# A change to a kernel

A Trainium2 kernel in raw Bass. Each change is traced through the code before it is run; then its result is given, and at the end why.

## The inputs

From the reference program:

~~~python
D_MODEL = 1024
BATCH = 1
SEQ = 512
DEPTH = 1
DEC_BATCH = 8
DEC_SEQ = 4
PAST_LEN = 1024
PAGE_SIZE = 128
EPS = 1e-6
SSD_HEAD_DIM = 64
SSD_INNER = D_MODEL
SSD_HEADS = SSD_INNER // SSD_HEAD_DIM
SSD_GROUPS = 4
SSD_HPG = SSD_HEADS // SSD_GROUPS
SSD_STATE = 128
SSD_CONV = 4
SSD_CHUNK = 128
SSD_CONV_DIM = SSD_INNER + 2 * SSD_GROUPS * SSD_STATE
ATT_HEADS = 8
ATT_HEAD_DIM = 128
ATT_KV_HEADS = 2
ATT_GROUP = ATT_HEADS // ATT_KV_HEADS
IDX_HEADS = 8
IDX_DIM = 64
TOPK_MAX = 256
Q_BLOCK = 128
N_BUCKETS = 32
MAX_DISTANCE = 128
SC_WIDTH = D_MODEL
SC_KERNEL = 3
N_EXPERT_GROUPS = 4
EXPERTS_PER_GROUP = 8
N_EXPERTS = N_EXPERT_GROUPS * EXPERTS_PER_GROUP
EXPERT_FF = 256
TOP_K_EXPERTS = 2
N_IN = sum(IN_SIZES)
kernel_name = "hybrid_ssd_dsa_shortconv_hmoe_step"
F32 = jnp.float32
~~~

The reference program's inputs, by name, type and shape:

~~~text
x_prompt: float32 [1, 512, 1024]
x_sample: float32 [8, 4, 1024]
c_prompt: float32 [1, 1024]
c_sample: float32 [8, 1024]
cache_k: float32 [1, 80, 128, 2, 128]
cache_v: float32 [1, 80, 128, 2, 128]
cache_kidx: float32 [1, 80, 128, 64]
state_ssm: float32 [1, 8, 16, 64, 128]
state_ssm_conv: float32 [1, 8, 3, 2048]
state_sc_conv: float32 [1, 8, 2, 1024]
page_table: int32 [8, 8]
ada_w: float32 [1, 1024, 6144]
ada_b: float32 [1, 6144]
norm1_w: float32 [1, 1024]
norm2_w: float32 [1, 1024]
w_in: float32 [1, 1024, 11352]
ssm_conv_w: float32 [1, 4, 2048]
ssm_conv_b: float32 [1, 2048]
ssm_dt_bias: float32 [1, 16]
ssm_a_log: float32 [1, 16]
ssm_d: float32 [1, 16]
ssm_norm_w: float32 [1, 1024]
sc_conv_w: float32 [1, 3, 1024]
rel_bias: float32 [32, 8]
w_out_ssm: float32 [1, 1024, 1024]
w_out_att: float32 [1, 1024, 1024]
w_out_sc: float32 [1, 1024, 1024]
w_o: float32 [1, 1024, 1024]
router_group_w: float32 [1, 1024, 4]
router_expert_w: float32 [1, 1024, 32]
exp_w_gate: float32 [1, 32, 1024, 256]
exp_w_up: float32 [1, 32, 1024, 256]
exp_w_down: float32 [1, 32, 256, 1024]
final_norm_w: float32 [1024]
~~~

## The kernel

This version passes the check below. Parts that the changes do not touch are left out, as marked.

~~~python
from collections import defaultdict
from contextlib import ExitStack
import numpy as np
import concourse.bass as bass
from concourse import mybir
F32 = mybir.dt.float32
I32 = mybir.dt.int32
U32 = mybir.dt.uint32
ACT = mybir.ActivationFunctionType
ALU = mybir.AluOpType
AX = mybir.AxisListType.X
P = 128
D = 1024
DC = D // P
# ... lines 15 to 19 left out
HALF = NT // 2
# ... lines 21 to 25 left out
KEYS = PAST + NEW
# ... lines 27 to 50 left out
RING = 8
# ... lines 52 to 54 left out
T_KI = 16
T_QI = T_KI + 1
# ... lines 57 to 62 left out
T_O = T_MERGE + 32
T_END = T_O + 8
def place(n):
    return (n - T_O) % RING
# ... lines 67 to 115 left out
CONST_W = _at
# ... lines 117 to 124 left out
PARAM_W = _at
class Link:
    def __init__(self, eng, sem, counts):
        self.eng, self.sem, self.counts = eng, sem, counts
    def __call__(self, ins):
        ins.then_inc(self.sem, 1)
# ... lines 131 to 135 left out
    def at(self, start, *dims, parts=P, base=0):
        n = int(np.prod(dims))
        assert start + n <= self.size, (start, dims, self.size)
        v = self.t[base:base + parts, start:start + n]
        if len(dims) == 2:
            v = v.rearrange("p (a b) -> p a b", b=dims[1])
        if len(dims) == 3:
            v = v.rearrange("p (a b c) -> p a b c", b=dims[1], c=dims[2])
        return v
def build(nc, ins, outs):
    ctx = ExitStack()
    with ctx:
        in_use = []
        def sem(name):
            in_use.append(nc.alloc_semaphore(name=name))
            return in_use[-1]
# ... lines 152 to 159 left out
        A = Arena(ctx.enter_context(nc.sbuf_tensor("arena", [P, size], F32)), size)
# ... lines 161 to 164 left out
        a_const, a_param = take(CONST_W), take(PARAM_W)
        def const(name, parts=P):
            at, w = CONST_AT[name]
            return A.at(a_const + at, w, parts=parts)
# ... lines 169 to 178 left out
        a_ring = take(RING * 1024)
        ring = A.at(a_ring, RING, DC * P)
        a_h = take(DC * NT)
        hT = A.at(a_h, DC, NT)
        a_x = take(DC * NT)
        xT = A.at(a_x, DC, NT)
# ... lines 185 to 200 left out
        a_ss = take(KEYS)
        score_s = A.at(a_ss, KEYS, parts=NEW)
# ... lines 203 to 206 left out
        pair = [psum[:, 2 * i:2 * i + 2, 0:HALF] for i in range(4)]
        QUARTERS = tuple((NEW * j, NEW) for j in range(4))
        QUARTER = NT // 4
        def quarters(ap):
            return ap.rearrange("p (q n) -> p q n", q=4)
        def square_sum(pe, sq, c, bank):
            for q in range(4):
                mm = pe.matmul(psum[32 * q:32 * q + 32, bank, 0:QUARTER], lhsT=const("ones")[:, 0:32],
                               rhs=sq[:, c, q * QUARTER:(q + 1) * QUARTER], start=(c == 0), stop=(c == DC - 1))
            return mm
        def spread_quarters(pe, rows, bank):
            for q in range(4):
                lo = 32 * q
                mm = pe.matmul(psum[:, bank + q, 0:QUARTER],
                               lhsT=const("ident")[lo:lo + 32, lo:lo + 1].to_broadcast([32, P]),
                               rhs=rows[lo:lo + 32, :], start=True, stop=True)
            return mm
# ... lines 224 to 230 left out
        w_full = [sem(f"weights_loaded{i}") for i in range(RING)]
        w_used = sem("w_used")
        def load_tile(sp, n):
            if n >= RING:
                sp.wait_ge(w_used, n - RING + 1)
            sp.dma_start(ring[:, place(n), :], ins["weights"][n]).then_inc(w_full[n % RING], 16)
        def load_tiles(sp, a, b):
            b = min(b, T_END)
            while a < b and (a % RING or b - a < RING):
                load_tile(sp, a)
                a += 1
            if a < b:
                with sp.Fori(a // RING, b // RING) as r:
                    for s in range(RING):
                        if a > 0:
                            sp.wait_ge(w_used, r * RING + (s - RING + 1))
                        sp.dma_start(ring[:, place(s), :], ins["weights"][bass.ds(r * RING + s, 1)].rearrange(
# ... lines 248 to 255 stand in the diff
            for j in range(4):
                mm = pe.matmul(psum[32 * j:32 * j + 32, bank, :], lhsT=c_silu[:, 2 * j + c2, :],
                               rhs=ring[:, place(first + j), c2 * 512:c2 * 512 + 512],
                               start=(c2 == 0), stop=(c2 == 1))
            return mm
        def gain_of(dve, link, k, name):
            link(dve.tensor_scalar(gain[:, k], mods[:, 24 * k + 8:24 * k + 16, :], 1.0, None, ALU.add))
            link(dve.tensor_tensor(gain[:, k], gain[:, k],
                                   param(name).unsqueeze(2).to_broadcast([P, DC, NSEQ]), ALU.mult))
        def project(pe, n, out, act):
            for c in range(DC):
                for h in range(2):
                    mm = pe.matmul(out[:, h, :], lhsT=w_of(n, c), rhs=act[:, c, h * HALF:(h + 1) * HALF],
                                   start=(c == 0), stop=(c == DC - 1))
            return mm
        def block_of(act, k, h):
            return act[:, 4 * k:4 * k + 4, h * HALF:(h + 1) * HALF]
        def half_product(pe, out, w, x, added=False, more=False):
            for c in range(4):
                mm = pe.matmul(out, lhsT=w[:, c * P:c * P + P], rhs=x[:, c, :], start=(c == 0 and not added), stop=(c == 3),
                               skip_group_check=added or more)
            return mm
        def act_sums(dve, t, act, link):
            for out, a, b in ((t[0], block_of(act, 0, 1), block_of(act, 0, 0)), (t[1], block_of(act, 1, 1), t[0]),
                              (t[2], block_of(act, 1, 1), block_of(act, 0, 1)), (t[3], block_of(act, 1, 0), t[1])):
                link(dve.tensor_tensor(out, a, b, ALU.subtract))
        def tile_halves(n, order=(0, 1)):
            return [ring[:, place(n + i), 512 * k:512 * k + 512] for i in order for k in range(2)]
        def weight_sum(dve, n, sums, k, link, order=(0, 1)):
# ... lines 285 to 291 stand in the diff
        def block_step(dve, k, at, u, c, took):
            if k == 0:
                took(dve.tensor_copy(u[0], at))
            elif k == 1:
                took(dve.tensor_tensor(c[0], u[0], at, ALU.add))
            elif k == 2:
                took(dve.tensor_tensor(u[0], u[0], at, ALU.add))
            elif k == 3:
                took(dve.tensor_tensor(u[1], u[0], at, ALU.add))
            elif k == 4:
                took(dve.tensor_tensor(c[2], u[1], at, ALU.add))
            elif k == 5:
                dve.tensor_tensor(c[3], u[1], at, ALU.add)
                took(dve.tensor_tensor(u[0], u[0], at, ALU.add))
# ... lines 306 to 309 left out
        def seven_operands(n, sums, act, t, order=(0, 1)):
            a11, a12, _, a22 = tile_halves(n, order)
            return ((a11, block_of(act, 0, 0)), (a12, block_of(act, 1, 0)), (sums[:, 1], t[1]), (sums[:, 2], t[2]),
                    (a22, t[3]), (sums[:, 0], t[0]), (sums[:, 3], block_of(act, 1, 1)))
# ... lines 314 to 319 left out
        dte = A.at(a_s6b + 1016, 5, H_SSD)
        a_neg = A.at(a_s6b + 1096, H_SSD)
        sp_e = A.at(a_s6b + 1112, 5, H_SSD)
        cs_rows = const("future")
        cs_dram = nc.dram_tensor("cs_dram", [P, P], F32).ap()
        y_rows = nc.dram_tensor("y_rows", [2 * NT, D], F32).ap()
        s_in, s_x, s_csilu, s_modps, s_gain = (sem(n) for n in (
            "in_loaded", "x_loaded", "c_silu_ready", "mods_in_psum", "gain_ready"))
        s_sq, s_ss, s_std, s_xn, s_h, s_hs, v_link1 = (sem(n) for n in (
            "squares_ready", "square_sums", "std_ready", "x_normed", "h_prompt", "h_sample", "dve_link1"))
        s_par, s_rstd1, s_rs1 = sem("params_loaded"), sem("rstd_ready1"), sem("rstd_spread1")
        s_rel, s_relout, s_reld, s_near = (sem(n) for n in (
            "rel_in_psum", "rel_in_sbuf", "rel_in_dram", "near_loaded"))
        rel_sb = A.at(a_x, REL, parts=H_ATT)
# ... lines 334 to 340 stand in the diff
            eng.dma_start(dst, src).then_inc(s_out, 16)
            outs_written[0] += 16
        a_sq, a_rstd = a_q, a_q + DC * NT
        sqT, rstd = A.at(a_sq, DC, NT), A.at(a_rstd, QUARTER)
        s_pt, s_kidx, s_ev2, s_relu, s_acc, s_pl, s_qs = (sem(n) for n in (
            "page_table_loaded", "kidx_loaded", "att_tile_out", "relu_ready", "relu_used", "index_logits",
            "qs_ready"))
        s_prod2, s_took2, s_wsum2, s_asum2 = (sem(n) for n in (
            "half_products2", "products_read2", "weight_sums2", "act_sums2"))
        TWO = [(T_QI, qiT[:, 0:2, :]), (T_QI + 2, qiT[:, 2:4, :]), (T_K, kT)] + [
            (T_Q + 2 * j, qT[:, 2 * j:2 * j + 2, :]) for j in range(4)]
        def bank_of_two(w, k):
            return psum[:, (7 * w + k + 3) % 4, 0:HALF]
        s_wisel, s_wi, s_sl, s_srelu, s_sscore, s_scopy = (sem(n) for n in (
# ... lines 355 to 358 left out
        rb = A.at(a_tmp, 2, 512)
        rs = A.at(a_x + 4 * NT, 4, 512)
        a_in = a_tmp + 3264 + 3 * W_SC + 2 * (W_XB - 3)
        qs = A.at(a_in, NB // 2 * 32)
        wi_rows = A.at(a_in + 128, 2, NEW)
        narrowT = A.at(a_in + 192, NT, parts=24, base=64)
        IDX_UNITS = [(qt, h) for qt in range(1, QT) for h in range(H_IDX)]
        IDX_AT = [6 * (j // 2) + 4 * (j % 2) for j in range(9)]
        s_kiout = sem("index_keys_out")
        s_smps, s_smout, s_kidup = sem("small_turned"), sem("small_out"), sem("index_keys_twice")
        KC = [(0, 512), (512, 512), (1024, NEW)]
        ROWS_BANK, TURN_BANK = (6, 7, 4, 5), (6, 6, 7, 4)
        with nc.Block() as block:
            @block.sync
# ... lines 373 to 385 stand in the diff
                             ins["params"][:, first_params:PARAM_W]).then_inc(s_in, 16)
                load_tiles(sp, T_KI + 3, T_KI + RING)
            @block.scalar
            def _(act):
                act.wait_ge(s_par, 16)
                act.activation(c_silu[:, :, 0:NSEQ], param("c").rearrange("p (c n) -> p c n", n=NSEQ),
                               ACT.Silu).then_inc(s_csilu, 1)
                def rows_out(g):
                    act.wait_ge(w_used, 4 * g + 4)
                    act.activation(mrow1[:, g * 512:g * 512 + 512], psum[:, ROWS_BANK[g], :],
# ... lines 396 to 412 stand in the diff
                    act.activation(hT[:, c, 0:SEQ], sqT[:, c, 0:SEQ], ACT.Identity,
                                   bias=mods[:, c, 0:1], scale=gain[:, 0, c, 0:1]).then_inc(s_h, 1)
            @block.tensor
            def _(pe):
                pe.wait_ge(s_csilu, 1)
                pe.wait_ge(s_pad, 1)
                def turn_rows(g):
                    pe.wait_ge(s_mrow1, g + 1)
                    for n in range(4 * g, 4 * g + 4):
                        mm = pe.matmul(psum[:, TURN_BANK[g], n * NSEQ:(n + 1) * NSEQ],
                                       lhsT=mrow1[:, n * P:n * P + P],
                                       rhs=const("stack")[:, 0:NSEQ], start=True, stop=True)
                    return mm
                def rows_of_tiles(g, a=0, b=4):
                    for j in range(a, b):
                        tile_ready(pe, 4 * g + j)
                        for c2 in range(2):
                            mm = pe.matmul(psum[32 * j:32 * j + 32, ROWS_BANK[g], :], lhsT=c_silu[:, 2 * j + c2, :],
# ... lines 431 to 465 stand in the diff
                dve.memset(c_silu[:, :, NSEQ:32], 0.0).then_inc(s_pad, 1)
                dve.memset(eps_col, EPS).then_inc(s_eps, 1)
                def modulated(n, a, b, bank):
                    dve.wait_ge(s_modps, n)
                    link(dve.tensor_tensor(
                        mods[:, a:b, :], psum[:, bank, a * NSEQ:b * NSEQ].rearrange("p (m n) -> p m n", n=NSEQ),
                        param("ada_b")[:, a:b].unsqueeze(2).to_broadcast([P, b - a, NSEQ]), ALU.add))
                def gains(c):
                    link(dve.tensor_scalar(gain[:, 0, c:c + 4], mods[:, 8 + c:12 + c, :], 1.0, None, ALU.add))
                    dve.tensor_tensor(gain[:, 0, c:c + 4], gain[:, 0, c:c + 4],
                                      param("norm1")[:, c:c + 4].unsqueeze(2).to_broadcast([P, 4, NSEQ]),
                                      ALU.mult).then_inc(s_gain, 1)
                def x_normed(c):
                    dve.tensor_tensor(quarters(sqT[:, c, :]), quarters(xT[:, c, :]),
                                      psum[:, 0:4, 0:QUARTER], ALU.mult).then_inc(s_xn, 1)
                def sampled(c):
                    dve.wait_ge(s_gain, 1 + c // 4)
                    dve.wait_ge(s_xn, c + 1)
                    new = sqT[:, c, SEQ:NT].rearrange("p (b t) -> p b t", t=NS)
                    link(dve.tensor_tensor(new, new, gain[:, 0, c, 1:NSEQ].unsqueeze(2).to_broadcast(
                        [P, NB, NS]), ALU.mult))
# ... lines 487 to 505 stand in the diff
                sp.dma_start(page_tab[:], ins["page_table"]).then_inc(s_pt, 16)
                load_tiles(sp, T_KI + RING, T_Q)
                sp.wait_ge(s_ev2, 1)
                write(sp, outs["ki"], kiT[0:D_IDX, :])
                load_tiles(sp, T_Q, T_Z + RING)
                sp.wait_ge(s_took2, 7 * 3)
                write(sp, outs["k"], kT)
                sp.wait_ge(s_ev2, 4)
                write(sp, outs["v"][:, 0:4, :], v_tok[:, 0:4, :])
                write(sp, outs["v"][0:NEW, 4, :], v_tok[0:NEW, 4, :])
            @block.gpsimd
            def _(pool):
                pool.wait_ge(s_pt, 16)
                for a in range(2):
                  with pool.Fori(0, NB // 2) as b:
                    of_seq = [pool.value_load(page_tab[0:1, bass.ds(b * PAGES + (a * (NB // 2) * PAGES + j), 1)],
                                              min_val=0, max_val=POOL - 1) for j in range(PAGES)]
                    for j in range(PAGES):
                        pool.dma_start(
                            kidx[64 * a:64 * a + 64, bass.ds(b, 1), j * PAGE:(j + 1) * PAGE].rearrange(
                                "p a n -> p (a n)"),
                            ins["pages_i"][bass.ds(of_seq[j], 1)].rearrange("a p n -> (a p) n"),
                        ).then_inc(s_kidx, 16)
            @block.tensor
            def _(pe):
                def two_tiles(w, between=()):
# ... lines 532 to 546 stand in the diff
                            pe.wait_ge(s_ev2, 2 if i == 21 else 4)
                        if i >= 4:
                            pe.wait_ge(s_took2, i - 3)
                        mm = half_product(pe, bank_of_two(w, k), wv, x)
                        if k < 6:
                            mm.then_inc(s_prod2, 1)
                        else:
                            mm.then_inc(w_used, 2)
                        for at, j in between:
                            if at == k:
                                index_unit(j)
                two_tiles(0)
                pe.wait_ge(s_in, 16 * 3)
                pe.wait_ge(s_ev2, 1)
                pe.matmul(psum[0:H_ATT, 7, 0:REL], lhsT=param("rel_bias", 32), rhs=const("rel_cols", 32),
# ... lines 562 to 573 left out
                tile_ready(pe, T_V)
                tile_ready(pe, T_V + 1)
                for u in range(3):
# ... lines 577 to 579 left out
                    for i in range(2 * u, min(2 * u + 2, 5)):
                        m = P if i < 4 else NEW
                        for kv in range(KV):
                            for c in range(DC):
                                mm = pe.matmul(psum[0:m, bank + i % 2, kv * P:kv * P + P],
                                               lhsT=hT[:, c, P * i:P * i + m], rhs=w_of(T_V + kv, c),
# ... lines 586 to 588 left out
                mm.then_inc(w_used, 2)
# ... lines 590 to 607 left out
            def _(act):
                def out(src, dst):
                    return act.activation(dst, src, ACT.Copy)
                act.wait_ge(w_used, T_KI + 1)
                out(pair[3][0:D_IDX], halves(kiT[0:D_IDX, :])).then_inc(s_kiout, 1)
                out(pair[3][64:88], halves(narrowT)).then_inc(s_ev2, 1)
# ... lines 614 to 623 left out
                for u in range(3):
# ... lines 625 to 628 left out
                    else:
                        act.wait_ge(w_used, T_V + 2)
                        out(psum[0:NEW, b, 0:256], v_tok[0:NEW, 4, :]).then_inc(s_ev2, 1)
                for k, (qt, h) in enumerate(IDX_UNITS):
# ... lines 633 to 639 left out
            def _(dve):
                link = link_of(dve, v_link2)
                dve.sem_inc(s_acc, 1)
                sum_link, act_link, took = link_of(dve, s_wsum2), link_of(dve, s_asum2), link_of(dve, s_took2)
# ... lines 644 to 658 left out
                def two_blocks(w, between=()):
                    n, dst = TWO[w]
                    for k in range(7):
                        if k < 6:
                            dve.wait_ge(s_prod2, 6 * w + k + 1)
                        else:
                            dve.wait_ge(w_used, n + 2)
                        block_step(dve, k, bank_of_two(w, k), (part2[:, 0, :], part2[:, 1, :]), blocks_of(dst), took)
# ... lines 667 to 676 left out
                act_sums(dve, t_h2, hT, act_link)
# ... lines 678 to 771 left out
            def _(sp):
                load_tiles(sp, T_Z + RING, T_SHORT + RING)
# ... lines 774 to 776 left out
            def _(pool):
                sum_link = link_of(pool, s_wsum3)
                pool.wait_ge(s_in, 16 * 3)
# ... lines 780 to 809 left out
                for w in range(N_SEVEN):
                    if w < 2:
                        pool.wait_ge(w_used, TWO[5 + w][0] + 2)
                    elif HOME2 <= w < HOME2 + 2:
                        pool.wait_ge(s_scd, 8)
                    else:
                        pool.wait_ge(w_used, pair_done(w - 2))
# ... lines 817 to 833 left out
            def _(pe):
# ... lines 835 to 859 left out
                def modulation(g):
                    first = ada_tile(g)
                    for j in range(4):
                        tile_ready(pe, first + j)
# ... lines 864 to 869 left out
                    mm.then_inc(w_used, 4)
# ... lines 871 to 919 left out
                def two_main(w):
                    n = main_tile(2 * w)
                    a11, a12, _, a22 = tile_halves(n)
                    sums = sums_of(w)
                    between(2 * w)
                    tile_ready(pe, n)
                    pe.wait_ge(s_took3 if w else s_took2, 5 * w - 3 if w else 46)
                    half_product(pe, bank3(w, 0), a11, block_of(hT, 0, 0), more=True).then_inc(s_prod3, 1)
                    pe.wait_ge(s_wsum3, 4 * w + 2)
                    pe.wait_ge(s_first3 if w else s_took2, 2 * w if w else 47)
                    half_product(pe, bank3(w, 1), sums[:, 1], t_h2[1]).then_inc(s_prod3, 1)
                    pe.wait_ge(s_took3 if w else s_took2, 5 * w - 1 if w else 48)
                    half_product(pe, bank3(w, 2), sums[:, 0], t_h2[0], more=True).then_inc(s_prod3, 1)
                    pe.wait_ge(s_wsum3, 4 * w + 3)
                    pe.wait_ge(s_took3 if w else s_took2, 5 * w if w else 49)
                    half_product(pe, bank3(w, 3), sums[:, 2], t_h2[2]).then_inc(s_prod3, 1)
                    between(2 * w + 1)
                    pe.wait_ge(s_first3, 2 * w + 1)
                    half_product(pe, bank3(w, 0), a12, block_of(hT, 1, 0), added=True).then_inc(s_prod3, 1)
                    tile_ready(pe, n + 1)
                    pe.wait_ge(s_took3, 5 * w + 1)
                    half_product(pe, bank3(w, 1), a22, t_h2[3]).then_inc(s_prod3, 1)
                    pe.wait_ge(s_wsum3, 4 * w + 4)
                    pe.wait_ge(s_took3, 5 * w + 3)
                    half_product(pe, bank3(w, 2), sums[:, 3], block_of(hT, 1, 1), added=True).then_inc(w_used, 2)
# ... lines 945 to 952 left out
            def _(act):
# ... lines 954 to 999 left out
                for u in range(N_MAIN + 1):
# ... lines 1001 to 1023 left out
                    if u % 6 == 0 and u:
                        g = u // 6 - 1
                        act.wait_ge(w_used, ada_tile(g) + 4)
# ... lines 1027 to 1060 left out
            def _(dve):
# ... lines 1062 to 1080 left out
                def top_round(rows):
                    for i, s in rows:
                        dve.max(best8[0:s.shape[0], i, :], s).then_inc(s_top, 1)
                    for n, (i, s) in enumerate(rows):
# ... lines 1085 to 1121 left out
                def modulation_out(g):
                    dve.wait_ge(s_mturn, g + 1)
                    at = T_KI + 4 * g
# ... lines 1125 to 1172 left out
                def read_seven(w):
                    u0, _ = parts_of(w)
                    dve.wait_ge(w_used, pair_done(w))
# ... lines 1176 to 1250 left out
            def eight_pages(eng, k, u, q, of_seq, landed):
                src = ins["pages_k" if u % 8 < 4 else "pages_v"]
# ... lines 1253 to 1261 left out
            def _(sp):
                sp.wait_ge(s_scd, 8)
                sp.wait_ge(w_used, pair_done(N_SEVEN - 2))
# ... lines 1265 to 1267 left out
            def _(pool):
                first = [page_numbers(pool, k, 0, 0) for k in range(2)]
                pool.wait_ge(s_scd, 8)
                for k in range(2):
                    pool.wait_ge(w_used, pair_done(N_SEVEN - 2 + k))
# ... lines 1273 to 1275 left out
            def _(pe):
# ... lines 1277 to 1281 left out
                def short_half(j):
# ... lines 1283 to 1285 left out
                    for k, bank, act_of in ((0, 5, yc), (1, 7 if j else 3, hT)):
                        n = T_SHORT + 2 * m + k
                        tile_ready(pe, n)
# ... lines 1289 to 1293 left out
                        for c in range(DC):
                            mm = pe.matmul(psum[:, bank, 0:HALF], lhsT=w_of(n, c),
                                           rhs=act_of[:, c, h * HALF:(h + 1) * HALF],
                                           start=(c == 0), stop=(c == DC - 1))
                        mm.then_inc(w_used if h else s_shps, 1)
                def small_sums():
# ... lines 1300 to 1303 left out
                    for i in range(5):
                        m = P if i < 4 else NEW
                        for k, (whole, new) in enumerate((("upto", "upto_new"), ("after", "after_new"))):
# ... lines 1307 to 1373 left out
            def _(act):
                def sigmoid(j):
                    m = j // 2
                    if j % 2:
                        act.wait_ge(w_used, T_SHORT + j + 1)
# ... lines 1379 to 1383 left out
                    if j % 2:
                        load_tile(act, T_SHORT + RING + j - 1)
                        load_tile(act, T_SHORT + RING + j)
# ... lines 1387 to 1476 left out
        retire([*w_full, w_used, s_out, *s_shout])
# ... lines 1478 to 1574 left out
        b2seq = A.at(a_const + CONST_AT["rel_cols"][0], 36, parts=NSEQ)
        seq_sel = A.at(a_const + CONST_AT["rel_cols"][0] + 36, NEW, parts=NSEQ)
# ... lines 1577 to 1579 left out
        def pairs_of(e):
            return pair[2], pair[3]
# ... lines 1582 to 1586 left out
        ad7 = [A.at(a_const + CONST_AT["future"][0], 256, parts=NEW), A.at(a_csilu, 256, parts=NEW)]
        with nc.Block() as block:
            @block.gpsimd
            def _(pool):
# ... lines 1591 to 1604 left out
                for k, (i, g) in enumerate(C_UNITS):
                    if i == 0:
                        continue
# ... lines 1608 to 1615 left out
            def _(sp):
# ... lines 1617 to 1619 left out
                def states_in(b):
                    sp.dma_start(states[:, b:b + 2, :], ins["state"].rearrange("n (b d) -> n b d", b=NB)[:, b:b + 2, :]
# ... lines 1622 to 1634 left out
                for i in range(4):
                    load_tile(sp, T_MERGE + RING + 2 * i)
                    load_tile(sp, T_MERGE + RING + 2 * i + 1)
# ... lines 1638 to 1644 left out
            def _(act):
# ... lines 1646 to 1652 left out
                for k, (i, g) in enumerate(C_UNITS):
# ... lines 1654 to 1693 left out
                for a, bank in enumerate((4, 6)):
# ... lines 1695 to 1712 left out
            def _(pe):
                def early_half(k):
                    assert k < N_HALF
                    n, act_of = T_MERGE + k // 2, (A.at(a_q, 8, NT), hT)[k // 2 % 2]
                    tile_ready(pe, n)
                    if k >= 2:
                        pe.wait_ge(s_earlyout, k - 1)
                    for c in range(DC):
                        mm = pe.matmul(psum[:, (2, 7)[k % 2], 0:HALF], lhsT=w_of(n, c),
# ... lines 1722 to 1724 left out
                    if k % 2:
                        pe.wait_ge(s_early, k + 1)
                        pe.sem_inc(w_used, 1)
# ... lines 1728 to 1963 left out
            def _(dve):
# ... lines 1965 to 1998 left out
                for q, (a, gp) in enumerate(ROUNDS7):
# ... lines 2000 to 2015 left out
            def _(sp):
# ... lines 2017 to 2019 left out
                load_tiles(sp, T_MERGE + 2 * RING, T_END)
            @block.scalar
            def _(act):
                def sigmoid(e):
                    act.wait_ge(w_used, T_MERGE + 2 * (EARLY + e) + 2)
# ... lines 2025 to 2040 left out
            def _(pe):
# ... lines 2042 to 2075 left out
                def late_tile(e, k):
                    u = T_MERGE + 2 * (EARLY + e) + k
                    tile_ready(pe, u)
                    if e:
                        pe.wait_ge(s_sig if k else s_pd, e)
                    project(pe, u, pairs_of(e)[k], (A.at(a_q, 8, NT), hT)[k]).then_inc(w_used, 1)
# ... lines 2082 to 2093 left out
                for w in range(N_SEVEN):
                    n = T_SEVEN + 2 * w
                    act_of, t = ((hT, t_h), (zT, t_z))[w % 2]
                    for k, (wv, x) in enumerate(seven_operands(n, wsum[:, w % 2], act_of, t)):
                        if k == 0:
                            tile_ready(pe, n)
# ... lines 2100 to 2108 left out
                        if k == 4:
                            tile_ready(pe, n + 1)
# ... lines 2111 to 2117 left out
                        mm = half_product(pe, psum[:, (7 * w + k) % 8, 0:HALF], wv, x)
                        if k < 6:
                            mm.then_inc(s_prod, 1)
                    mm.then_inc(w_used, 2)
            @block.vector
            def _(dve):
                link = link_of(dve, v_link8)
                sum_link, act_link, took = link_of(dve, s_wsum), link_of(dve, s_asum), link_of(dve, s_took)
                def seven_blocks(w, dst):
# ... lines 2127 to 2129 left out
                    for k in range(7):
                        if k < 6:
                            dve.wait_ge(s_prod, 6 * w + k + 1)
                        else:
                            dve.wait_ge(w_used, n + 2)
# ... lines 2135 to 2172 left out
                act_sums(dve, t_h, hT, act_link)
# ... lines 2174 to 2181 left out
                for w in range(N_SEVEN):
                    if w % 2 == 0:
                        seven_blocks(w, sgw)
                        continue
# ... lines 2186 to 2191 left out
                    if w == 3:
                        act_link(dve.tensor_tensor(t_m[0], block_of(merged, 0, 1), block_of(merged, 0, 0), ALU.subtract))
# ... lines 2194 to 2221 left out
            order = [("gate_up", 0, q) for q in range(4)]
            for p in range(1, NP):
                if p == NP - 1:
                    order += [("down", p - 1, h) for h in range(2)]
                order += [("gate_up", p, q) for q in range(4)]
                if p < NP - 1:
                    order += [("down", p - 1, h) for h in range(2)]
            order += [("down", NP - 1, h) for h in range(2)]
            block_of_part = {part: at for at, part in enumerate(order)}
            assert len(order) == len(block_of_part) == BLOCKS
            def gate_up_block(p, q):
                return block_of_part["gate_up", p, q]
            def down_block(p, h):
                return block_of_part["down", p, h]
# ... lines 2236 to 2242 stand in the diff
                return [i for i in range(BLOCKS) if i not in alone and at not in alone
                        and i // 2 % (SLOTS // 2) == at // 2 % (SLOTS // 2)]
            def loaded_by(at):
                if at in alone:
                    return 16, alone_from[at] + 16
                return 16 * len(sharing(at)), 16 * sum(i <= at // 2 * 2 + 1 for i in sharing(at))
            a_e = a_q + 8192
            xg_all = A.at(a_e, XG, D)
            xg = [xg_all[:, i, :] for i in range(XG)]
            xgT = A.at(a_e + 2048, DC * P)
            yst = A.at(a_e + 3072, D)
            actb = A.at(a_e + 4096, 2, FF)
            actT = A.at(a_e + 4608, 2, 2 * P)
            sil = A.at(a_e + 5120, 2, FF)
# ... lines 2257 to 2307 left out
            tok_slot = [A.at(a_gain + P * i, P) for i in range(3)] + [A.at(a_const + CONST_AT["rel_cols"][0] + P * i, P) for i in range(2)]
            slot_tok = A.at(a_const + CONST_AT["future"][0], NT)
# ... lines 2310 to 2314 left out
            new11 = hT[:, :, SEQ:NT]
            assert T_END - T_O == RING
            sums_o = [wsum[:, 0], A.at(a_xb + DC * NT, 4, 512), A.at(a_ring, 4, 512), A.at(a_xb + DC * NT, 4, 512)]
            h2_rows = nc.dram_tensor("h2_rows", [NT, D], F32).ap()
            def keep_busy(pe, bank, *widths):
                for n in widths:
                    pe.matmul(psum[:, bank, 0:n], lhsT=const("ident"), rhs=xT[:, 0, 0:n], start=True, stop=True)
            @block.sync
            def _(sp):
                sp.dma_start(xT, ins["x"]).then_inc(s_x10, 16)
            @block.tensor
            def _(pe):
                for v in range(4):
                    n = T_O + 2 * v
                    for k, (wv, x) in enumerate(seven_operands(n, sums_o[v], merged, t_m, SWAPPED)):
                        j = 7 * v + k
                        if k == 0:
                            tile_ready(pe, n + 1)
# ... lines 2333 to 2344 left out
                        if k == 4:
                            tile_ready(pe, n)
# ... lines 2347 to 2350 left out
                        mm = half_product(pe, psum[:, (j + 4) % 8, 0:HALF], wv, x)
                        if k < 6:
                            mm.then_inc(s_prod, 1)
                    mm.then_inc(w_used, 2)
                    if v == 0:
                        pe.wait_ge(w_used, T_O + 2)
                        pe.sem_inc(s_room, 1)
            @block.vector
            def _(dve):
# ... lines 2360 to 2362 left out
                def residual(m, src):
                    gate, dst, new = mods[:, 16 + m, :], xT[:, m, 0:SEQ], xT[:, m, SEQ:NT]
# ... lines 2365 to 2368 left out
                def scaled_new(a, b):
                    dve.tensor_tensor(new11[:, a:b].rearrange("p c (b t) -> p c b t", t=NS),
                                      xT[:, a:b, SEQ:NT].rearrange("p c (b t) -> p c b t", t=NS),
                                      gain[:, 1, a:b, 1:NSEQ].unsqueeze(3).to_broadcast([P, b - a, NB, NS]),
                                      ALU.mult).then_inc(s_xn, 1)
                for out, a, b in ((t_m[1], block_of(merged, 1, 1), t_m[0]),
                                  (t_m[2], block_of(merged, 1, 1), block_of(merged, 0, 1)),
                                  (t_m[3], block_of(merged, 1, 0), t_m[1])):
                    act_link(dve.tensor_tensor(out, a, b, ALU.subtract))
                for v in range(4):
                    n = T_O + 2 * v
                    for k in range(7):
                        if k < 6:
                            dve.wait_ge(s_prod, 6 * (N_SEVEN + v) + k + 1)
                        else:
                            dve.wait_ge(w_used, n + 2)
# ... lines 2385 to 2395 left out
                dve.tensor_scalar(hT[:, 7, 0:SEQ], xT[:, 7, 0:SEQ], gain[:, 1, 7, 0:1], None,
# ... lines 2397 to 2404 left out
            def _(act):
                act.activation(small[:, 0, 0:1], eps_col[:, 0:1], ACT.Sqrt)
                for c in range(DC):
# ... lines 2408 to 2410 left out
                    act.activation(sq11[:, c % 4, :], xT[:, c, :], ACT.Square).then_inc(s_sq11, 1)
                    if c < DC - 1:
                        act.activation(hT[:, c, 0:SEQ], xT[:, c, 0:SEQ], ACT.Identity,
# ... lines 2414 to 2419 left out
                def rows_out(i):
                    m = P if i < 4 else NEW
                    act.wait_ge(s_row_ps, i + 1)
                    b = 4 - 4 * (i % 2)
                    row = rows11[0:m, i, :]
                    src = psum[0:m, b:b + 2, :]
                    out = row.rearrange("p (a n) -> p a n", n=512)
                    if i < 4:
                        act.activation(out, src, ACT.Identity, scale=rcol[:, i:i + 1]).then_inc(s_row_sb, 1)
                    else:
                        act.activation(out, src, ACT.Copy).then_inc(s_row_sb, 1)
                    if i < 4 and i % 2:
                        act.wait_ge(s_row_sb, i + 1)
                        act.dma_start(h2_rows[(i - 1) * P:(i + 1) * P, :].rearrange("(i p) n -> p i n", p=P),
                                      rows11[:, i - 1:i + 1, :]).then_inc(s_h2w[i // 2], 16)
                    if i == 4:
                        act.wait_ge(s_row_sb, i + 1)
                        act.dma_start(h2_rows[SEQ:NT, :], row).then_inc(s_h2w[2], 16)
                act.wait_ge(s_rcol, 1)
                for i in range(NR):
                    rows_out(i)
# ... lines 2441 to 2445 left out
            def _(pe):
                def logits(c):
                    for g, n in ((0, 256), (1, 256 + NEW)):
                        mm = pe.matmul(psum[64 * g:64 * g + 36, 0, 0:n], lhsT=router[:, c, :],
                                       rhs=hT[:, c, 256 * g:256 * g + n], start=(c == 0), stop=(c == DC - 1))
# ... lines 2451 to 2476 left out
                def turn_rows(i):
                    m = P if i < 4 else NEW
                    if i >= 2:
                        pe.wait_ge(s_row_sb, i - 1)
                    if i == 4:
                        pe.wait_ge(s_hs11, 2)
                    b = 4 - 4 * (i % 2)
                    for c in range(DC):
                        mm = pe.transpose(psum[0:m, b + c // 4, (c % 4) * P:(c % 4) * P + P],
                                          hT[:, c, i * P:i * P + m], const("ident"))
                    mm.then_inc(s_row_ps, 1)
                for i in range(NR):
                    turn_rows(i)
# ... lines 2490 to 2581 left out
            def _(sp):
# ... lines 2583 to 2586 left out
                def block_in(r, at):
# ... lines 2588 to 2595 left out
                    src = ins["w_gu"][4 * p + i] if kind == "gate_up" else ins["w_down"][2 * p + i]
                    sp.dma_start(blk[slot], src).then_inc(signal_of(at), 16)
                trips = sp.to_reg(1)
                with sp.Fori(0, trips) as r:
                    for at in range(BLOCKS):
# ... lines 2601 to 2604 left out
                        if at in (10, 11):
                            sp.wait_ge(w_used, T_O + 2 * (at - 8))
                        if at == 12:
                            sp.wait_ge(w_used, T_END)
# ... lines 2609 to 2765 left out
            def _(dve):
# ... lines 2767 to 2814 left out
                def weights(n):
# ... lines 2816 to 2844 left out
                weights(1)
# ... lines 2846 to 2850 left out
                with dve.Fori(0, rounds(dve)) as r:
# ... lines 2852 to 2875 left out
                    weights(r + 2)
# ... lines 2877 to 2921 left out
            def _(pe):
# ... lines 2923 to 2944 left out
                def turn_rows(i):
                    if i == 3:
                        pe.wait_ge(s_pool13, 1)
                    else:
                        pe.wait_ge(s_yc, 1 + ADDED.index(i))
                    m = P if i < 4 else NEW
                    for c in range(DC):
                        mm = pe.matmul(turned(c, i), lhsT=yr[0:m, i, c * P:c * P + P], rhs=const("ident", m)[:, 0:m],
                                       start=False, stop=(i % 2 == 1 or i == 4), is_transpose=True,
                                       skip_group_check=True)
                        if i == 3 and c % 2:
                            mm.then_inc(s_pe13, 1)
                    if i in (1, 4):
                        mm.then_inc(s_pe13, 1)
                last_pair(pe, 0, 4, DC)
                turn_rows(0)
                last_pair_new()
                turn_rows(1)
                turn_rows(4)
# ... lines 2964 to 2967 left out
                turn_rows(2)
                turn_rows(3)
# ... lines 2970 to 2984 left out
            def _(act):
                def scaled(h, chunks):
                    for c in chunks:
                        act.activation(scaled_x(h, c), xT[:, c, PART[h][0]:PART[h][0] + 4 * PART[h][1]], ACT.Identity,
# ... lines 2989 to 2999 left out
                for c in range(DC):
                    act.wait_ge(s_yres, YRES[0, c])
                    act.activation(sq13[:, c, 0:256], xT[:, c, 0:256], ACT.Square).then_inc(s_sq13, 1)
# ... lines 3003 to 3006 left out
                for c in range(DC):
# ... lines 3008 to 3010 left out
                    act.activation(sq13[:, c, 256:NT], xT[:, c, 256:NT], ACT.Square).then_inc(s_sq13, 1)
# ... lines 3012 to 3015 left out
            def _(dve):
# ... lines 3017 to 3022 left out
                def residual(half, a, b):
                    for c in range(a, b):
                        dve.wait_ge(s_pe13, 1 if half == 0 else 3 + c // 2)
                        dst = xT[:, c, 256 * half:256 * half + 256]
# ... lines 3027 to 3033 left out
                def final(h, a, b):
                    dve.wait_ge(s_std13, 2 * h + 2)
                    for c in range(a, b):
                        if c not in POOLS[h]:
                            dve.scalar_tensor_tensor(part_quarters(sq13[:, c, :], h), part_quarters(xT[:, c, :], h),
# ... lines 3039 to 3059 left out
            def _(pool):
# ... lines 3061 to 3064 left out
                pool.tensor_tensor(xT[:, :, SEQ:NT], xT[:, :, SEQ:NT], tmp13, ALU.add).then_inc(s_pool13, 1)
# ... lines 3066 to 3071 left out
def inputs_of(x_prompt, x_sample, c_prompt, c_sample, cache_k, cache_v, cache_kidx, state_ssm, state_ssm_conv,
# ... lines 3073 to 3093 left out
    main = np.concatenate([main.reshape(8, 6, P, D), ada[T_KI:].reshape(8, 4, P, D)], 1).reshape(80, P, D)
    stream = [ada[:T_KI], tiles(narrow), cut(O_QI, 512),
# ... lines 3096 to 3100 left out
    weights = np.concatenate(stream, 0)
    assert weights.shape[0] == T_END
# ... lines 3103 to 3131 left out
    arrays = {"weights": weights, "params": params, "consts": np.concatenate(list(shape_constants().values()), 1),
# ... lines 3133 to 3137 left out
def launch(nc, arrays):
    ins = {k: nc.dram_tensor(f"in_{k}", a.shape, mybir.dt.from_np(a.dtype), kind="ExternalInput").ap()
           for k, a in arrays.items()}
    outs = {k: nc.dram_tensor(f"out_{k}", s, F32, kind="ExternalOutput").ap() for k, s in OUTS.items()}
    build(nc, ins, outs)
# ... lines 3143 to 3165 left out
~~~

## The check

Each version is built for the chip and then run in the instruction-level simulator with its race detector on. The run must end, and the outputs must be finite and agree with the reference within bounds. A version can fail by a data race, a semaphore race, a deadlock, NaN or inf, wrong values, a read of memory that it has not written, or a refusal by the build. The simulator fills memory that was never written with NaN and refuses most reads of bytes that still belong to an earlier tile. The race detector takes semaphore waits and drains, with what follows from them, as order. Queue order serves between TensorE's matmuls and transposes, except in the row-tile case below; on another engine it does not order a compute instruction's write after an earlier compute instruction's read, whatever the distance. It also counts as data races, when nothing orders them, two engines on one PSUM bank and 32-partition quadrant, reads included; two matmuls from different row tiles of one tiling mode into one bank and quadrant; and two Pool instructions in which different Q7 cores both read or both write the same 16 partitions, the cores being counted from each operand's start partition. A wait on an engine's compute instruction covers its earlier compute instructions. Most reads of SBUF or PSUM bytes last written under another tensor's name are refused, padding included.

## Change 1, to the kernel above

~~~diff
--- before.py
+++ after.py
@@ -248,8 +248,10 @@
                             "a p n -> (a p) n")).then_inc(w_full[s], 16)
                 for n in range(b // RING * RING, b):
                     load_tile(sp, n)
+        def full_count(n):
+            return 16 * (n // RING + 1 - (n > T_KI and n % RING == T_KI % RING))
         def tile_ready(pe, n):
-            pe.wait_ge(w_full[n % RING], 16 * (n // RING + 1))
+            pe.wait_ge(w_full[n % RING], full_count(n))
         def w_of(n, c, a=0, b=P):
             return ring[:, place(n), c * P + a:c * P + b]
         def modulation_half(pe, first, bank, c2):
@@ -285,7 +287,7 @@
             a11, a12, a21, a22 = tile_halves(n, order)
             if k == 0:
                 for i in (n, n + 1):
-                    dve.wait_ge(w_full[i % RING], 16 * (i // RING + 1))
+                    dve.wait_ge(w_full[i % RING], full_count(i))
             a, b, op = ((a21, a22, ALU.add), (sums[:, 0], a11, ALU.subtract), (a11, a21, ALU.subtract),
                         (a12, sums[:, 1], ALU.subtract))[k]
             link(dve.tensor_tensor(sums[:, k], a, b, op))
@@ -334,7 +336,8 @@
         near = A.at(a_xb, H_ATT, 2 * P)
         s_eps, s_mrow1 = sem("eps_ready"), sem("modulation_rows1")
         mrow1 = A.at(a_tmp, T_KI * P)
-        s_pad = sem("c_silu_padded")
+        s_pad, s_kiw = sem("c_silu_padded"), sem("key_tile_loaded")
+        ki_w = A.at(a_ss, DC * P)
         s_out = sem("out_written")
         outs_written = [0]
         def write(eng, dst, src):
@@ -373,13 +376,14 @@
             def _(sp):
                 first_params, first_consts = PARAM_AT["norm2"][0], CONST_AT["upto"][0]
                 sp.dma_start(A.at(a_param, first_params), ins["params"][:, 0:first_params]).then_inc(s_par, 16)
-                for n in range(4):
+                sp.dma_start(A.at(a_const, first_consts), ins["consts"][:, 0:first_consts]).then_inc(s_in, 16)
+                sp.dma_start(xT, ins["x"]).then_inc(s_x, 16)
+                for n in range(12):
                     load_tile(sp, n)
-                sp.dma_start(A.at(a_const, first_consts), ins["consts"][:, 0:first_consts]).then_inc(s_in, 16)
-                for n in range(4, RING):
+                sp.dma_start(ki_w, ins["weights"][T_KI]).then_inc(s_kiw, 16)
+                for n in range(12, T_KI):
                     load_tile(sp, n)
-                sp.dma_start(xT, ins["x"]).then_inc(s_x, 16)
-                load_tiles(sp, RING, T_KI + 3)
+                load_tiles(sp, T_KI + 1, T_KI + 3)
                 sp.dma_start(A.at(a_const + first_consts, CONST_W - first_consts),
                              ins["consts"][:, first_consts:CONST_W]).then_inc(s_in, 16)
                 sp.dma_start(A.at(a_param + first_params, PARAM_W - first_params),
@@ -396,17 +400,17 @@
                                    ACT.Copy).then_inc(s_mrow1, 1)
                 act.wait_ge(s_eps, 1)
                 act.activation(rstd[:, 0:1], eps_col[:, 0:1], ACT.Sqrt)
-                rows_out(0)
-                rows_out(1)
                 act.wait_ge(s_x, 16)
                 for c in range(DC):
                     act.activation(sqT[:, c, :], xT[:, c, :], ACT.Square).then_inc(s_sq, 1)
                 act.wait_ge(s_ss, 1)
                 act.activation(rstd, psum[:, 0, 0:QUARTER], ACT.Sqrt, bias=eps_col[:, 0:1],
                                scale=1.0 / D).then_inc(s_std, 1)
+                rows_out(0)
+                rows_out(1)
                 rows_out(2)
                 for c in range(DC):
-                    if c == 2:
+                    if c == 4:
                         rows_out(3)
                     act.wait_ge(s_gain, 1 + c // 4)
                     act.wait_ge(s_xn, c + 1)
@@ -431,35 +435,35 @@
                                            rhs=ring[:, place(4 * g + j), c2 * 512:c2 * 512 + 512],
                                            start=(c2 == 0), stop=(c2 == 1))
                         mm.then_inc(w_used, 1)
-                rows_of_tiles(0)
-                rows_of_tiles(1)
-                pe.wait_ge(s_in, 16)
-                pe.wait_ge(s_mrow1, 2)
-                turn_rows(0)
-                turn_rows(1).then_inc(s_modps, 1)
-                for c in range(DC):
-                    pe.wait_ge(s_sq, c + 1)
-                    mm = square_sum(pe, sqT, c, 0)
-                    if c in (4, 6):
-                        rows_of_tiles(2, c // 2 - 2, c // 2 - 1)
-                mm.then_inc(s_ss, 1)
-                rows_of_tiles(2, 2, 4)
-                turn_rows(2).then_inc(s_modps, 1)
-                pe.wait_ge(s_rstd1, 1)
-                spread_quarters(pe, rstd, 0).then_inc(s_rs1, 1)
-                rows_of_tiles(3)
                 def first_tile(a, b):
                     for c in range(a, b):
                         pe.wait_ge(s_h, c + 1)
                         pe.wait_ge(s_hs, c + 1)
                         for h in range(2):
-                            mm = pe.matmul(pair[3][:, h, :], lhsT=w_of(T_KI, c), rhs=hT[:, c, h * HALF:(h + 1) * HALF],
+                            mm = pe.matmul(pair[3][:, h, :], lhsT=ki_w[:, c * P:c * P + P], rhs=hT[:, c, h * HALF:(h + 1) * HALF],
                                            start=(c == 0), stop=(c == DC - 1))
                     return mm
-                tile_ready(pe, T_KI)
-                first_tile(0, 1)
+                pe.wait_ge(s_in, 16)
+                for c in range(DC):
+                    pe.wait_ge(s_sq, c + 1)
+                    mm = square_sum(pe, sqT, c, 0)
+                mm.then_inc(s_ss, 1)
+                rows_of_tiles(0)
+                pe.wait_ge(s_rstd1, 1)
+                spread_quarters(pe, rstd, 0).then_inc(s_rs1, 1)
+                rows_of_tiles(1)
+                turn_rows(0)
+                turn_rows(1).then_inc(s_modps, 1)
+                rows_of_tiles(2)
+                turn_rows(2).then_inc(s_modps, 1)
+                pe.wait_ge(s_kiw, 16)
+                first_tile(0, 2)
+                rows_of_tiles(3)
+                first_tile(2, 4)
                 turn_rows(3).then_inc(s_modps, 1)
-                first_tile(1, DC).then_inc(w_used, 1)
+                tile_ready(pe, T_KI + 1)
+                half_product(pe, bank_of_two(0, 0), tile_halves(T_KI + 1)[0], block_of(hT, 0, 0)).then_inc(s_prod2, 1)
+                first_tile(4, DC).then_inc(w_used, 1)
             @block.vector
             def _(dve):
                 link = link_of(dve, v_link1)
@@ -487,19 +491,19 @@
                     dve.tensor_tensor(hT[:, c, SEQ:NT].rearrange("p (b t) -> p b t", t=NS), new,
                                       mods[:, c, 1:NSEQ].unsqueeze(2).to_broadcast([P, NB, NS]),
                                       ALU.add).then_inc(s_hs, 1)
-                modulated(1, 0, 8, 6)
                 dve.wait_ge(s_std, 1)
                 dve.reciprocal(rstd, rstd).then_inc(s_rstd1, 1)
+                dve.wait_ge(s_rs1, 1)
+                for c in range(DC):
+                    x_normed(c)
+                modulated(1, 0, 8, 6)
                 modulated(2, 8, 12, 7)
                 gains(0)
-                dve.wait_ge(s_rs1, 1)
                 for c in range(4):
-                    x_normed(c)
                     sampled(c)
                 modulated(3, 12, 16, 4)
                 gains(4)
                 for c in range(4, DC):
-                    x_normed(c)
                     sampled(c)
             @block.sync
             def _(sp):
@@ -532,15 +536,19 @@
                     n = TWO[w][0]
                     for k, (wv, x) in enumerate(seven_operands(n, wsum2[:, w % 2], hT, t_h2)):
                         i = 7 * w + k
+                        if i == 0:
+                            continue
                         if k == 0:
                             tile_ready(pe, n)
                         if k == 2:
                             pe.wait_ge(s_wsum2, 4 * w + 2)
-                            pe.wait_ge(s_asum2, 4)
+                            pe.wait_ge(s_asum2, 2)
                         if k == 3:
                             pe.wait_ge(s_wsum2, 4 * w + 3)
+                            pe.wait_ge(s_asum2, 3)
                         if k == 4:
                             tile_ready(pe, n + 1)
+                            pe.wait_ge(s_asum2, 4)
                         if k == 6:
                             pe.wait_ge(s_wsum2, 4 * w + 4)
                         if i in (21, 23):
@@ -2236,7 +2244,7 @@
             def loads_of(slot):
                 return -(-(BLOCKS - slot) // SLOTS)
             alone = {at: w_full[i] for i, at in enumerate((BLOCKS - 5, BLOCKS - 3, BLOCKS - 1))}
-            alone_from = {at: 16 * -(-(T_END - i) // RING) for i, at in enumerate(alone)}
+            alone_from = {at: 16 * (-(-(T_END - i) // RING) - (i == T_KI % RING)) for i, at in enumerate(alone)}
             def signal_of(at):
                 return alone[at] if at in alone else blk_full[at // 2 % (SLOTS // 2)]
             def sharing(at):
~~~

### Trace

1. The hunks, in order:
 - `full_count` counts one load fewer on `w_full[0]` for tiles after 16. It feeds `tile_ready` and `weight_sum`.
 - New semaphore `s_kiw` and view `ki_w = A.at(a_ss, DC * P)`.
 - sync: params, consts, x, tiles 0..11, `ki_w`, tiles 12..15, then 17 and 18.
 - scalar: squares and `rstd` come before `rows_out(0)` and `rows_out(1)`; `rows_out(3)` moves to c == 4.
 - tensor: square sums (bank 0) come first, then rows and turns (banks 6, 7, 4, 5) interleaved with `first_tile` (banks 6, 7). The first half product (bank 3) moves ahead of `first_tile(4, DC)`.
 - vector: all eight `x_normed` come before `modulated(1, ...)`.
 - `two_tiles`: i == 0 is skipped, and the `s_asum2` waits become 2, 3, 4.
 - `alone_from` drops 16 for index 0.

2. Counts of `w_full`. Residue 0 has tiles 0, 8, 24, ..., so the values are 16, 32, 48. `full_count(24)` = 16*(3+1-1) = 48, and `full_count(8)` = 32. `full_count(16)` would give 48, but the only printed wait on tile 16, `tile_ready(pe, T_KI)`, is removed. Tile 17: 16*(2+1) = 48 on `w_full[1]`, after loads 1, 9, 17. For the last use, `T_END` tiles leave ceil(T_END/8) - 1 loads on `w_full[0]`; `alone_from` subtracts exactly that one for i == 0. Indices 1 and 2 keep their counts. The sums agree.

3. Does skipping tile 16 break reuse of a ring slot? Tile 24 goes where tile 8 lies and waits `w_used >= 17`. Tile 8's use brought the count to 9, and `first_tile(4, DC).then_inc(w_used, 1)` still brings it to 17. Later numbering is unchanged. The calls `load_tiles(17, 19)` and `load_tiles(19, 24)` load 17, 18 and 19..23, with thresholds 10 to 16. Nothing is loaded twice.

4. `ki_w` size: `take(KEYS)` gives 1024 + 32 = 1056 words on all 128 partitions, and `ki_w` needs 1024. The DMA writes [128, 1024] under the arena's name; the tensor engine waits `s_kiw` 16 before reading. The slice `ki_w[:, c*P:c*P+P]` matches `w_of(T_KI, c)`. `score_s` belongs to index scoring, whose logits come after this projection on the tensor queue. Other aliases of `a_ss` stand in left-out lines, so none is established.

5. Can the new queues lock? Sync issues consts and x before any wait. Load 8 waits `w_used` 1, load 11 waits 4. Tensor waits `s_csilu`, `s_pad`, `s_in`, then `s_sq` 1..8; scalar needs only `s_par`, `s_eps`, `s_x`. Then `s_ss` releases scalar, `s_std` releases vector, and tensor runs tiles 0..3 before waiting `s_rstd1`. `rows_out(0)` wants 4 and `rows_out(1)` wants 8, both given before or by `rows_of_tiles(1)`; `turn_rows(0)` and `turn_rows(1)` follow. Tiles 8..11 give 12, then `turn_rows(2)` gives `s_modps` 2.

6. The middle and the last trips. `first_tile(0, 2)` needs `s_h` 2 and `s_hs` 2. Scalar reaches c = 0..3 with `s_gain` 1 and `s_xn`; vector has `modulated(2)` and `gains(0)` after `s_modps` 2. Before c == 4 neither engine needs tiles 12..15. `ki_w` itself waits only behind load 11, whose threshold is 4. Then `rows_of_tiles(3)` gives 16; `first_tile(2, 4)` needs `s_h` 4, reached before `rows_out(3)`. `turn_rows(3)` needs `s_mrow1` 4, which `rows_out(3)` gives, and `s_modps` 3 releases vector and then c = 4..7. No cycle.

7. Banks 6 and 7. `turn_rows(0)` overwrites bank 6 after `s_mrow1` 1, so scalar's read has ended; at that time scalar may read bank 7 only. The removed `s_mrow1` 2 wait is recovered inside `turn_rows(1)`. `turn_rows(2)` writes bank 7 after `s_mrow1` 3, while vector may read bank 6. `first_tile(0, 2)` then writes both; `s_hs` >= 1 follows `modulated(1)` and `modulated(2)` on vector, and a wait on an engine's compute instruction covers its earlier compute instructions. That closes those reads. No other matmul enters 6 or 7 until c = 7, so no start flag clears the open sums; the PSUM page of the Trainium skill limits clearing to the bank and quadrants written.

8. Banks 4 and 5: `turn_rows(3)` writes bank 4 after `rows_out(2)` is known done through `s_mrow1`. `modulated(3)` reads it after `s_modps` 3. Bank 5 is read only by `rows_out(3)` after 16.

9. Bank 3 for the early product: `bank_of_two(0, 0)` = (0+0+3)%4 = 3. `spread_quarters` left `rstd` there, read by `x_normed` for all eight chunks. Could vector still be reading? All eight `x_normed` now precede `sampled(0)`, and tensor has waited `s_hs` 4. Closed. Bank 0 is taken at i = 1, bank 3 again at i = 4 behind `s_took2` 1.

10. Operands of that product: `block_of(hT, 0, 0)` is chunks 0..3, columns 0..271, covered by `s_h` 4. `a11` is tile 17, covered by `tile_ready`. `s_prod2` gets its first increment here and i == 0 is skipped, so six per pair still hold. The `continue` also skips `between`, but `two_tiles(0)` passes none. i == 1 reads chunks 4..7, covered by `first_tile(4, DC)`.

11. `s_asum2`: `act_sums` writes t[0], t[1], t[2], t[3] in order. k = 2 uses t[1] (2), k = 3 uses t[2] (3), k = 4 uses t[3] (4), k = 5 uses t[0]. Each threshold covers its operand.

12. Vector order. `x_normed` overwrites `sqT` after `s_rs1`, which comes later on tensor than `square_sum`. `xT` is loaded, since `s_std` follows scalar's `s_x` wait. `param("ada_b")` is read after `s_modps`, which leads back to `s_par`. `sampled(c)` still waits `s_xn` and `s_gain`; scalar reads only columns 0..511 of `sqT`, and `sampled` rewrites 512..543.

13. Shared `s_in`: the second consts DMA is issued only after `w_used` 11, and tensor waited `s_in` 16 before its first `w_used` increment. The DMA page's warning on two in-flight DMAs sharing one semaphore does not bite here. `s_kiw` has one DMA and one wait.

14. Weighing: no certain or possible fault was found. The riskiest new access is the DMA into `ki_w`; `pe.wait_ge(s_kiw, 16)` closes its read, and only unseen aliases of `a_ss` or waits in omitted lines remain. The early write of bank 3 is closed by `pe.wait_ge(s_hs, c + 1)`. The forecast is a pass.

Verdict before the run: it passes the check (chance of passing: 83 in 100).

### Result

The version passed the check.

## Why change 1 passed

A near version deadlocked:

~~~text
DeadlockException: Deadlock detected!
simulate(): machine quiescent with 46 timeline(s) still parked — deadlock:
  core 0 I-12242: parked on SemWait { wait: SyncWait { sync_type: semaphore, id: 100, ant_name: Some("weights_loaded0"), wait_mode: sem_ge_reg, wait_value: None, wait_reg: Some("PE_tmp_12239") }, receive_overhead_ns: 29 }
  core 0 I-12429: parked on SemWait { wait: SyncWait { sync_type: semaphore, id: 180, ant_name: Some("gate_up"), wait_mode: sem_ge_reg, wait_value: None, wait_reg: Some("Activation_tmp_12426") }, receive_overhead_ns: 8 }
[cut]
~~~

From that version to this one:

~~~diff
--- before.py
+++ after.py
@@ -2245,5 +2245,5 @@
                 return -(-(BLOCKS - slot) // SLOTS)
             alone = {at: w_full[i] for i, at in enumerate((BLOCKS - 5, BLOCKS - 3, BLOCKS - 1))}
-            alone_from = {at: 16 * -(-(T_END - i) // RING) for i, at in enumerate(alone)}
+            alone_from = {at: 16 * (-(-(T_END - i) // RING) - (i == T_KI % RING)) for i, at in enumerate(alone)}
             def signal_of(at):
                 return alone[at] if at in alone else blk_full[at // 2 % (SLOTS // 2)]
~~~

The easiest place to break is the count on `w_full[0]`. Tile 16 (`T_KI`) now lands in `ki_w` and signals `s_kiw`, so residue 0 gets one load fewer. `full_count` mends the waits of later tiles: tile 24 is the third load there, and 16*(3+1-1) = 48.

The same semaphore serves again in the expert stage, through `alone = {at: w_full[i] ...}`, for block `BLOCKS - 5`. `loaded_by` gives an increment of 16 and a first target of `alone_from[at] + 16`. The near version kept `16 * -(-(T_END - i) // RING)` for i = 0, which counts tile 16's missing load. After that block's first load the semaphore stands 16 below the target. The message shows TensorE parked on `weights_loaded0` with a register value; the scalar engine's wait on `gate_up` is likely downstream of it. The term `- (i == T_KI % RING)` removes 16 for index 0 only; indices 1 and 2 lost no load.

The deciding rule comes from the code: a `wait_ge` target must not exceed the increments really issued, and to cover a load it must be at least their sum up to that load. The message confirms it. In the kernel before the change, tile 16 still incremented `w_full[0]`, so the old base was right.

The new reads are closed as well: `pe.wait_ge(s_kiw, 16)` covers `ki_w`, and the `s_hs` wait reaching 4 puts every `x_normed` read of bank 3 before the early product.

On a chip. No chip run of this version is shown, and a pass in the simulator leaves that open.

The trace in hindsight. The forecast was right. Step 2 decided it: it subtracted the missing load both in `full_count` and in `alone_from`, there for index 0 alone, and the subtraction in `alone_from` is exactly what the near version lacked. Recounting the thresholds 10 to 16 for tiles 17 to 23, bank 3 for the first product, and the `s_asum2` values 2, 3, 4 gives the same numbers. Steps 4 and 14 left open other uses of `a_ss` and waits in omitted lines; the pass settles these for the checker.

To carry over. When one load is moved off a shared, cumulative semaphore, recount every later wait on it, including stages that reuse it under another name with a base computed from the old number of loads.
